# A change to a kernel

A Trainium2 kernel in raw Bass. Each change is traced through the code before it is run; then its result is given, and at the end why.

## The inputs

From the reference program:

~~~python
D_MODEL = 2048
BATCH = 1
SEQ = 256
DEPTH = 1
PLE_DIM = 256
MIX_WIDTH = D_MODEL
LRU_WIDTH = MIX_WIDTH // 2
LRU_BLOCKS = 16
LRU_BLOCK_DIM = LRU_WIDTH // LRU_BLOCKS
CONV_WIDTH = 4
LRU_C = 8.0
HEAD_DIM = 64
N_HEADS = (MIX_WIDTH - LRU_WIDTH) // HEAD_DIM
N_KV = 4
HEADS_PER_KV = N_HEADS // N_KV
KV_W = N_KV * HEAD_DIM
CMP_LEN = 32
CMP_STRIDE = 16
CMP_HIDDEN = 256
SEL_BLOCK = 64
N_SELECT = 16
N_LOCAL_FORCED = 2
WINDOW = 512
Q_BLOCK = 128
SEL_Q_CHUNK = 32
N_BUCKETS = 32
MAX_DISTANCE = 128
D_FF = 4 * D_MODEL
NORM_EPS = 1e-6
NEG_INF = -1e30
FORCE_SCORE = 1e4
IN_SIZES = (LRU_WIDTH, LRU_WIDTH, N_HEADS * HEAD_DIM, KV_W, KV_W, KV_W, KV_W, KV_W, KV_W, 3 * N_HEADS)
IN_DIM = sum(IN_SIZES)
SPLIT_POINTS = tuple(int(v) for v in np.cumsum(IN_SIZES)[:-1])
DEPTH_2 = 2
N_EVEN = (DEPTH_2 + 1) // 2
N_ODD = DEPTH_2 // 2
SB_HEADS = 8
SB_HEAD_DIM = 128
SB_WIDTH = SB_HEADS * SB_HEAD_DIM
SB_BLOCK = 128
GLA_HEADS = 8
GLA_DK = 64
GLA_DV = 128
GLA_GATE_RANK = 16
def setup_inputs(seed=0):
    out = dict(first_inputs(seed))
    for name, value in second_inputs(seed + 1).items():
        if name != "x":
            out[name + "_2"] = value
    return out
def setup_inputs(seed=0):
    import zlib
    import numpy as np
    out = dict(_drawn_inputs(seed))
    spreads = {}
    factors = {'lru_ba': 8.0,
     'lru_bx': 8.0,
     'cmp_pe_k': 4.219,
     'b_gate_2': 2.683,
     'gla_norm_gain_2': 8.0,
     's5_lambda_re_2': 8.0,
     's5_b_re_2': 2.994,
     's5_b_im_2': 3.067,
     's5_c_re_2': 2.982,
     's5_c_im_2': 3.005}
    for name, (base, spread) in spreads.items():
        noise = np.random.default_rng([zlib.crc32(name.encode()), seed]).standard_normal(out[name].shape)
        drawn = base * np.exp(spread * noise) if base else spread * noise
        out[name] = __import__('jax').numpy.asarray(drawn.astype(out[name].dtype))
    for name, factor in factors.items():
        out[name] = (out[name] * factor).astype(out[name].dtype)
    return out
~~~

## The kernel

This version passes the check below. Parts that the changes do not touch are left out, as marked.

~~~python
import numpy as np
import math
from contextlib import ExitStack
import concourse.bass as bass
from concourse import mybir
F32 = mybir.dt.float32
FR = mybir.dt.float32r
ALU = mybir.AluOpType
ACT = mybir.ActivationFunctionType
AX = mybir.AxisListType
P = 128
T = 256
D = 2048
DT = D // P
# ... lines 15 to 22 left out
ROWS = 32
FF2_GROUPS = (16, 16, 12)
SHORT = FF2_GROUPS[-1] // 2 * P
SBH = 8
LEVELS = 8
def phases(plan):
    out = []
    if "mix1" in plan:
        out += [("in1", 19), ("cmp", 2), ("out1", 8)]
    if "mlp" in plan:
        for g in range(FF1_GROUPS):
            out += [(f"up1_{g}", 8), (f"down1_{g}", 8)]
    if "ple" in plan:
        out += [("proj", 1), ("gate", 8)]
    if "mix2" in plan:
        out += [("in2", 25), ("out2", 8)]
    for s, l in (("ffn0", 0), ("ffn1", 1)):
        if s == "ffn1" and "s5" in plan:
            out += [("glu", 16)]
        if s in plan:
            for g, n in enumerate(FF2_GROUPS):
                out += [(f"up2_{l}_{g}", n), (f"down2_{l}_{g}", 8)]
    at, table = 0, {}
    for name, n in out:
        table[name] = (at, at + n)
        at += n
    return table, at
COLUMNS = [("norm_mix_pre", 16), ("norm_mix_post", 16), ("norm_mlp_pre", 16), ("norm_mlp_post", 16),
           ("gnorm", 16), ("norms2", 128), ("conv_w", 32), ("conv_b", 8), ("lru_ba", 8), ("lru_bx", 8),
           ("lru_lambda", 8), ("pe_k", 16), ("pe_v", 16), ("w2_k", 256), ("w2_v", 128),
           ("b_gate", 4), ("gla_gain", 8), ("any_cmp", 1),
           ("lam_re", 64), ("lam_im", 64), ("log_step", 64)]
COL, NCOL = {}, 0
for _name, _n in COLUMNS:
    COL[_name] = (NCOL, NCOL + _n)
    NCOL += _n
def build(nc, plan, x_t, stream, columns, p_t, lru_w, onehot, rel_bias, toeplitz, sb_mask, gla_masks,
          gate_up, s5_b, s5_bt, s5_c, s5_d, s5_place, powers, out):
    PH, NPAIRS = phases(plan)
    sems = {}
    ctx = ExitStack()
    def sem(name):
        if name not in sems:
            sems[name] = ctx.enter_context(nc.semaphore(name))
        return sems[name]
    BASE = 16640
    def at(name, kib, shape, dtype=F32):
        return nc.alloc_sbuf_tensor_at(name, shape, dtype, offset=BASE + int(kib * KB))
    res = at("res", 0, [P, DT, T])
    act = at("act", 16, [P, DT, 2 * T], FR)
    w_raw = at("w_raw", 48, [P, 4, HALF * P])
    w_hi = at("w_hi", 64, [P, 4, HALF * P], FR)
    w_lo = at("w_lo", 80, [P, 4, HALF * P], FR)
    low = at("low", 96, [P, 2, T])
    ev = at("ev", 98, [P, 2, T])
    fv = at("fv", 100, [P, 2, T])
    sg = at("sg", 102, [P, 2, T])
    rms = at("rms", 104, [P, T])
    ssum = at("ssum", 105, [P, T])
    rstd = at("rstd", 106, [P, T])
    cols = at("cols", 107, [P, NCOL])
    eps_col = at("eps_col", 110.5625, [P, 1])
    lru_c = at("lru_c", 110.59375, [P, LT])
    no_use = at("no_use", 110.65625, [P, 1])
    exp_use = at("exp_use", 110.71875, [P, 1])
# ... lines 88 to 93 stand in the diff
    z = at("z", A, [P, 49, T])
    lru_x = at("lru_x", A + 38, [P, LT, T])
    lru_r = at("lru_r", A + 46, [P, LT, T])
    lru_i = at("lru_i", A + 54, [P, LT, T])
    lru_a = at("lru_a", A + 62, [P, LT, T])
    lru_wt = at("lru_wt", A + 86, [P, 2, LT, HD])
    lam8 = at("lam8", A + 90, [P, 64])
    bias_cmp = at("bias_cmp", A + 74, [P, 2, NH, NCMP])
    fwd_hot = at("fwd_hot", A + 70, [33, 511])
    rev_hot = at("rev_hot", A + 72, [33, 384])
    rel = at("rel", A + 73.5, [33, NH])
    rel_rows = at("rel_rows", A + 76, [NH, 384])
    blk = at("blk", A + 78, [P, 2, 16, NG * NCMP])
    blk_s = at("blk_s", A + 46, [P, 2, 16, 2 * NG * NCMP], FR)
    hid = at("hid", A + 62, [P, 2, 2, NG * NCMP])
    hid_t = at("hid_t", A + 86, [NG * NCMP, 2, T])
    k_cmp = at("k_cmp", A + 63, [P, 2, 2, NCMP])
    v_cmp = at("v_cmp", A + 64, [NCMP, NG * HD])
    v_tok = at("v_tok", A + 65, [P, 2, 2, T])
    g_tok = at("g_tok", A + 69, [P, 2, 48])
    p_cmp = at("p_cmp", A + 38, [P, 2 * NH, NCMP])
    s_first, s_more = at("s_first", A + 40, [P, 2, 2, 384]), at("s_more", A + 88, [P, 2, 2, 384])
    def s_att(hh):
        return (s_first, s_more)[hh // 2 % 2][:, hh % 2, :, :]
    pt_att = at("pt_att", A + 51, [P, 4, 2, 384])
    lru_n = at("lru_n", A + 78, [P, LT, T])
    pt_cmp = at("pt_cmp", A + 46, [NCMP, 2, 2, T])
    stat = at("stat", A + 50, [P, 256])
    bias = at("bias", 16, [P, NH, 384])
    ffn = at("ffn", A, [P, DT, 2 * T], FR)
    y = at("y", A + 38, [P, DT, T])
    sq = at("sq", -3, [P, 3, T])
    pj = at("pj", A, [P, DT, T])
    act_g = at("act_g", A + 54, [P, DT, 2 * T], FR)
    p_s = at("p_s", A + 86, [P, 2, 2 * T], FR)
    p_in = at("p_in", A + 90, [P, 2, T])
    SBQ, SBK, LR, GQ, GK, SBV, GR, GV = 0, 8, 16, 17, 21, 25, 33, 41
    mask_sb = at("mask_sb", A + 50, [P, 384])
    w_gu = at("w_gu", A + 51.5, [16, 512])
    sb_v = at("sb_v", A + 53.5, [P, 2, 1024])
    zs = at("zs", A + 61.5, [P, SBH, 384])
    se = at("se", A + 73.5, [P, SBH, 384])
    gl = at("gl", A + 85.5, [P, 4, T])
    cum = at("cum", A + 89.5, [P, 4, T])
    one_row = at("one_row", A + 93.5, [P, T])
    dec = at("dec", A + SBK, [P, 2, 4 * T])
    lv_home = [A + 73.5, A + 77.5, A + 81.5, A + SBV, A + SBV + 4, A + 61.5, A + 65.5, A + 69.5]
    kq_lv = [at(f"kq_lv{l}", lv_home[l], [P, 4, T]) for l in range(LEVELS)]
    o_rms = at("o_rms", A + 50, [P, 2, T])
    masks = at("masks", A + 53.5, [P, LEVELS - 1, P])
    gn_root = at("gn_root", A + 57, [2, T])
    gn_rstd = at("gn_rstd", A + 58, [2, T])
    row_of = at("row_of", A + 59, [2, 2, P])
    pick = at("pick", A + 60, [P, 3])
    pm = at("pm", A + 85.5, [P, 2, 2, 384])
    v_t = at("v_t", 100, [P, 2, 4, P])
    s5t = at("s5t", -15, [P, 35, 64])
    c_part = at("c_part", -6, [P, 8, 5, 16])
    c_half = at("c_half", A + 34, [P, 2, 32, 16])
    cd = at("cd", A + 54, [P, 2, 64, 5, 16])
    pow_t = at("pow_t", A + 90, [64, 2, 4, P])
    pow_b = [at(f"pow_b{w}", A + 24 + 2 * w, [P, 4, 2, 64]) for w in range(2)]
    b_part = [at(f"b_part{w}", A + 28 + 2 * w, [P, 2, 4, 64]) for w in range(2)]
    lhs_home = [-15, -13, -11, -9, -7, -5, A + 34, A + 36] + [16 + 2 * k for k in range(8)]
    b_lhs = [at(f"b_lhs{k}", lhs_home[k], [P, 2, 4, 64]) for k in range(DT)]
# ... lines 159 to 210 left out
    if "mix1" in plan:
        order += ["in1", "lru", "nsa", "post1"]
    if "mlp" in plan:
        order += ["mlp", "post_mlp"]
    if "mix2" in plan:
        order += ["in2", "post2"]
    if "ffn0" in plan:
        order += ["ffn0", "post_ffn0"]
    if "s5" in plan:
        order += ["s5", "post_s5"]
# ... lines 221 to 228 left out
    adds = [n for n in ["post1", "post_mlp", "gate", "post2", "post_ffn0", "post_s5", "post_ffn1"]
            if n in NORM or n == "gate" and "ple" in plan]
    ADDS = {n: DT * (k + 1) for k, n in enumerate(adds)}
    before = {"in1": 0, "mlp": ADDS.get("post1", 0), "gate": ADDS.get("post_mlp", 0),
              "in2": ADDS.get("gate", 0), "ffn0": ADDS.get("post2", 0), "s5": ADDS.get("post_ffn0", 0),
              "ffn1": ADDS.get("post_s5", 0)}
# ... lines 235 to 247 left out
    for s, sizes, tag in (("mlp", (16,) * FF1_GROUPS, "1_"), ("ffn0", FF2_GROUPS, "2_0_"),
# ... lines 249 to 330 left out
    def _(sp_eng):
# ... lines 332 to 390 left out
    def _(s):
# ... lines 392 to 423 left out
        def norm(name, src, kt, sq_t, width, ready):
            n = NORM[name]
            for k in range(kt if ready else 0):
                s.wait_ge(*ready(k))
                a(sq_t[:, k, :], src[:, k, :], ACT.Square).then_inc(squared, 1)
            s.wait_ge(sum_spread, n + 1)
            a(rms[:, :], m[5][:, 0:T], ACT.Sqrt, bias=eps_col[:, :], scale=1.0 / width).then_inc(root_taken, 1)
# ... lines 431 to 460 left out
        if "mix1" in plan:
# ... lines 462 to 558 left out
            norm("lru", z, 8, lru_n, LT * P, None)
# ... lines 560 to 687 left out
        if "mlp" in plan:
            feed_forward("mlp", "mlp", up1_low, "post1", lambda k: col("norm_mlp_pre", k))
# ... lines 690 to 834 left out
        if "ffn0" in plan:
            feed_forward("ffn0", "ffn0", up2_low, "post2", gain2(0, 2))
# ... lines 837 to 903 left out
        if "ffn1" in plan:
            feed_forward("ffn1", "ffn1", up2_low, "post_s5", gain2(1, 2))
# ... lines 906 to 914 left out
    def _(v):
# ... lines 916 to 936 left out
        def add_residual(post, gain, low_part=None, between=None):
# ... lines 938 to 940 left out
            e.tensor_tensor(rms[:, :].rearrange("p (b q) -> p b q", b=2), ident[:, :].unsqueeze(1).to_broadcast([P, 2, P]),
# ... lines 942 to 972 left out
        def norm(name, src, kt, gain, dst):
            n = NORM[name]
            v.wait_ge(root_taken, n + 1)
            e.reciprocal(rstd[:, :], rms[:, :]).then_inc(rstd_ready, 1)
            v.wait_ge(rstd_ready, n + 1)
            for k in range(kt):
                e.scalar_tensor_tensor(dst[:, k, :], src[:, k, :], gain(k), rstd[:, :],
                                       ALU.mult, ALU.mult).then_inc(scaled, 1)
# ... lines 981 to 1014 left out
        if "mix1" in plan:
# ... lines 1016 to 1183 left out
            norm("nsa", z[:, 8:16, :], 8, lambda k: col("gnorm", 8 + k), z[:, 24:32, :])
# ... lines 1185 to 1339 left out
        if "mlp" in plan:
            feed_forward("mlp", "mlp", up1, "post1", lambda k: col("norm_mix_post", k), lambda k: col("norm_mlp_pre", k))
# ... lines 1342 to 1378 left out
        if "mix2" in plan:
# ... lines 1380 to 1453 left out
            e.tensor_copy(row_of[:, :, :], ident[0:2, 0:2].unsqueeze(2).to_broadcast([2, 2, P])).then_inc(sem("row_of"), 1)
            def selects(it):
                t, part = it // 5, it % 5
                for x in range(2):
                    for hh in range(2):
# ... lines 1459 to 1463 left out
                        if part == 0 and x == 0:
                            if t >= 2:
                                v.wait_ge(sem("go_step"), 2 * t - 2)
                            e.tensor_tensor(now, new, ident[:, :].unsqueeze(1).to_broadcast([P, 2, P]), ALU.mult).then_inc(sem("selected"), 1)
# ... lines 1468 to 1496 left out
        if "ffn0" in plan:
            feed_forward("ffn0", "ffn0", up2, "post2", gain2(0, 1), gain2(0, 2))
# ... lines 1499 to 1574 left out
        if "ffn1" in plan:
            feed_forward("ffn1", "ffn1", up2, "post_s5", gain2(1, 1), gain2(1, 2))
            add_residual("post_ffn1", gain2(1, 3))
    @block.gpsimd
    def _(g):
        e = nc.gpsimd
        e.memset(ones[:, :], 1.0).then_inc(setup, 1)
        e.memset(neg_ones[:, :], -1.0).then_inc(setup, 1)
        e.memset(eps_col[:, :], EPS).then_inc(setup, 1)
        e.memset(ident[:, :], 0.0).then_inc(sem("ident0"), 1)
        g.wait_ge(sem("ident0"), 1)
        e.affine_select(out=ident[:, :], in_=ident[:, :], compare_op=ALU.not_equal, fill=1.0, base=0,
# ... lines 1587 to 1603 left out
        if "mix1" in plan:
# ... lines 1605 to 1607 left out
            square_sum("post1", lambda i, w: None, lambda i, w: (drained, 2 * i + (2 * PH["out1"][0] + w + 1)))
# ... lines 1609 to 1645 left out
        if "mix2" in plan:
# ... lines 1647 to 1672 left out
            square_sum("post2", lambda i, w: None, lambda i, w: (drained, 2 * i + (2 * PH["out2"][0] + w + 1)))
        if "ffn0" in plan:
            feed_forward("ffn0", "ffn0", True)
        if "s5" in plan:
# ... lines 1677 to 1679 left out
            square_sum("post_s5", lambda i, w: None, lambda i, w: (sem("glu_y"), 2 * i + (w + 1)))
# ... lines 1681 to 1683 left out
    def _(pe):
        mm = nc.tensor.matmul
        def unit(i, w, x, kt, n=T, tile_ready=None, two_back=False, lone=False):
# ... lines 1687 to 1691 left out
            hk = kt // 2
# ... lines 1693 to 1704 left out
                last.then_inc(halves_used, 3 if lone and h else 1)
        def first_pair(pre, act=act, squares=True, between=None):
            i = PH[FIRST[pre]][0]
            def add_square(k):
                pe.wait_ge(squared, SQUARED[pre] + k + 1)
                last = mm(m[5][:, 0:T], ones[:, :], y[:, k, :], start=(k == 0), stop=(k == DT - 1))
                if k == DT - 1:
                    last.then_inc(sum_spread, 1)
            for h in range(2):
                pe.wait_ge(lo_ready, 4 * i + (2 + 2 * h if pre == "in1" else 3 + h))
                for k8 in range(HALF):
                    k = HALF * h + k8
                    wt = slice(k8 * P, k8 * P + P)
                    pe.wait_ge(act_ready, DT * ACTS[pre] + k + 1)
                    for w in range(2):
                        mm(m[w][:, :], w_hi[:, 2 * w + h, wt], act[:, k, :], start=(k == 0), stop=False)
                    for w in range(2):
                        last = mm(m[w][:, T:2 * T], w_lo[:, 2 * w + h, wt], act[:, k, 0:T], start=False, stop=(k == DT - 1))
                    if k8 == HALF - 1:
                        last.then_inc(halves_used, 1 + 2 * h)
                    if k and squares:
                        add_square(k - 1)
                    if between:
                        between(k)
            if squares:
                add_square(DT - 1)
        def gemm(name, x, kt, tile_ready, behind=None, entered=None, after_first=None, between=None, quiet=None, lone=False):
            start, end = PH[name]
            if entered:
                first_pair(entered, act_g if entered == "gate" else act, entered not in ("gate", "out1", "out2", "glu"), between)
                if after_first:
                    after_first()
                for w in range(2):
                    unit(start + 1, w, x, kt, two_back=True)
                begin = start + 2
            else:
                unit(start, 0, x, kt, tile_ready=tile_ready)
                if after_first:
                    after_first()
                if behind and not quiet:
                    behind(0)
                unit(start, 1, x, kt)
                if behind and not quiet:
                    behind(1)
                begin = start + 1
            looped = end if not behind else start + quiet if quiet else begin
            if looped > begin:
                with pe.Fori(begin, looped) as i:
                    for w in range(2):
                        unit(i, w, x, kt)
            for i in range(looped, end):
                for w in range(2):
                    if lone and i == end - 1:
                        if w == 0:
                            unit(i, w, x, kt, lone=True)
                            behind(2 * (i - start))
                    else:
                        unit(i, w, x, kt)
                        behind(2 * (i - start) + w)
        x_act = lambda k, a_, b_: act[:, k, a_:b_]
        x_ffn = lambda k, a_, b_: ffn[:, k, a_:b_]
        def s5_slot(u):
            if u == 12:
                pe.wait_ge(sem("s5_ang"), 3)
                for r in range(2):
# ... lines 1770 to 1792 stand in the diff
        if "mix1" in plan:
            pe.wait_ge(sem("hots"), 32)
            def bias_windows(a, b):
                for n in range(a, b):
                    s0 = 352 - 16 * n
                    mm(m[3][:, n * NH:(n + 1) * NH], fwd_hot[:, s0:s0 + 128], rel[:, :], start=True, stop=True)
            bias_windows(0, 10)
            def after_pair():
                bias_windows(10, NCMP + 8)
                pe.wait_ge(sem("rev_hot"), 16)
                mm(m[2][0:NH, 0:384], rel[:, :], rev_hot[:, :], start=True, stop=True).then_inc(sem("setup_mm"), 1)
            def lru_gates(u):
                j = u - 18
                if not 0 <= j < LT:
                    return
                if j == 0:
                    pe.wait_ge(consts, NEARLY)
                    pe.wait_ge(sem("lru_loaded"), 16)
                pe.wait_ge(sem("lru_conv"), 4 * j + 4)
                if j >= 2:
                    pe.wait_ge(sem("lru_sig"), 2 * (j - 1))
                for wx in range(2):
                    for h in range(2):
                        pr = slice(64 * h, 64 * h + 64)
                        last = mm(m[j % 2][pr, wx * T:(wx + 1) * T], lru_wt[pr, wx, j, :], lru_x[pr, j, :], start=True, stop=True)
                last.then_inc(sem("lru_mm"), 1)
            gemm("in1", x_act, 16, act_tile("in1"), behind=lru_gates, entered="in1", after_first=after_pair, quiet=LT, lone=True)
            pe.wait_ge(sem("in1_z"), 37)
            for tb in range(2):
                for at_, tile in enumerate((30, 34)):
                    for f in range(2):
                        last = nc.tensor.transpose(m[2 + tb][:, 256 * at_ + 128 * f:256 * at_ + 128 * f + 128],
                                                   z[:, tile + f, 128 * tb:128 * tb + 128], ident[:, :])
            last.then_inc(sem("tok_mm"), 1)
            def turn_gates():
                pe.wait_ge(sem("gate_sig"), 1)
                for tb in range(2):
                    last = nc.tensor.transpose(m[4][:, 48 * tb:48 * tb + 48], z[0:48, 36, 128 * tb:128 * tb + 128], ident[0:48, 0:48])
                last.then_inc(sem("tok_mm"), 1)
            for kv in range(2):
                pe.wait_ge(sem("blk_ready"), kv + 2)
                i = PH["cmp"][0] + kv
                for q in range(4):
                    pe.wait_ge(lo_ready, 4 * i + q + 1)
                    for n in range(4):
                        k, wt = 4 * q + n, slice(T * n, T * n + T)
                        high, rest = blk_s[:, kv, k, 0:60], blk_s[:, kv, k, 60:120]
                        mm(m[kv][0:60, 0:T], high, w_hi[:, q, wt], start=(k == 0), stop=False)
                        mm(m[kv][0:60, 0:T], high, w_lo[:, q, wt], start=False, stop=False)
                        last = mm(m[kv][0:60, 0:T], rest, w_hi[:, q, wt], start=False, stop=(k == DT - 1))
                    last.then_inc(halves_used, 1)
                    if kv == 0 and q == 0:
                        turn_gates()
            def lru_sum(k0, k1):
                for k in range(k0, k1):
                    pe.wait_ge(squared, SQUARED["lru"] + k + 1)
                    last = mm(m[5][:, 0:T], ones[:, :], lru_n[:, k, :], start=(k == 0), stop=(k == 7))
                if k1 == 8:
                    last.then_inc(sum_spread, 1)
            def pair_scores(j):
                for at_ in range(2):
                    kt = (28, 32)[at_] + j // 4
                    if j:
                        pe.wait_ge(sem("s_bias"), 4 * j - 1 + at_)
                    for h in range(2):
                        pr = slice(64 * h, 64 * h + 64)
                        mm(score_bank[h][at_][:, 128:384], z[pr, 16 + j, 128:256], z[pr, kt, :], start=True, stop=True)
                    for h in range(2):
                        pr = slice(64 * h, 64 * h + 64)
                        mm(score_bank[h][at_][:, 0:128], z[pr, 16 + j, 0:128], z[pr, kt, 0:128], start=True, stop=True).then_inc(sem("s_mm"), 1)
            def turn_hidden(kv):
                pe.wait_ge(sem("tok_cp"), 2)
                pe.wait_ge(sem("hid_ready"), kv + 1)
                for f in range(2):
                    last = nc.tensor.transpose(m[2 + kv][:, 60 * f:60 * f + 60], hid_t[:, kv, 128 * f:128 * f + 128], ident[0:60, 0:60])
# ... lines 1868 to 1879 left out
                    last = mm(m[4][0:NCMP, 64 + 64 * g_:128 + 64 * g_], hid[:, 1, f, g_ * NCMP:(g_ + 1) * NCMP],
                              cols[:, w2v + 64 * f:w2v + 64 * f + 64], start=(f == 0), stop=(f == 1))
            last.then_inc(sem("cmp_mm"), 1)
            lru_sum(2, 8)
            pe.wait_ge(sem("cmp_cp"), 5)
            for b in range(2):
                for j in range(NH // 2):
                    last = mm(m[4][:, 30 * (8 * b + j):30 * (8 * b + j + 1)], z[:, 16 + j, 128 * b:128 * b + 128],
                              k_cmp[:, j // 4, :, :].rearrange("p h n -> p (h n)"), start=True, stop=True)
            last.then_inc(sem("cmp_scores"), 1)
            def cmp_weights(j):
                if j >= 1:
                    pe.wait_ge(sem("pct_cp"), j)
                else:
                    pe.wait_ge(root_taken, NORM["lru"] + 1)
                    pe.wait_ge(sem("cmp_p"), 1)
                for h in range(2):
                    for b in range(2):
                        last = nc.tensor.transpose(m[5][0:NCMP, T * h + 128 * b:T * h + 128 * b + 128],
                                                   p_cmp[:, 16 * b + 2 * j + h, :], ident[:, :])
                last.then_inc(sem("pct_mm"), 1)
            def transposes(hh):
                pe.wait_ge(sem("att_p"), 2 * hh + 2)
                for at_ in range(2):
                    if hh:
                        pe.wait_ge(sem("pt_cp"), 2 * hh + at_ - 1)
                    for n in range(3):
                        last = nc.tensor.transpose(m[2 + at_][:, 128 * n:128 * n + 128], s_att(hh)[:, at_, 128 * n:128 * n + 128], ident[:, :])
                    last.then_inc(sem("pt_mm"), 1)
            def pair_results(j):
                pe.wait_ge(sem("pct_cp"), j + 1)
                if j:
                    pe.wait_ge(sem("o_cp"), j)
                o = [m[4][64 * h:64 * h + 64, :] for h in range(2)]
                head = lambda h: slice(64 * (2 * (j // 4) + h), 64 * (2 * (j // 4) + h) + 64)
                for h in range(2):
                    mm(o[h][:, 0:T], v_cmp[:, head(h)], pt_cmp[:, j % 2, h, :], start=True, stop=False)
                for at_ in range(2):
                    pe.wait_ge(sem("pt_cp"), 2 * (2 * j + 1) + at_ + 1)
                    for h in range(2):
                        mm(o[h][:, 0:T], v_tok[:, 0, at_, head(h)], pt_att[:, (2 * j + h) % 4, at_, 0:T], start=False, stop=False)
                    for h in range(2):
                        last = mm(o[h][:, 128:T], v_tok[:, 1, at_, head(h)], pt_att[:, (2 * j + h) % 4, at_, T:384],
                                  start=False, stop=(at_ == 1))
                        if at_:
                            last.then_inc(sem("pv_mm"), 1)
            def nsa_sum(k0, k1):
                for k in range(k0, k1):
                    pe.wait_ge(squared, SQUARED["nsa"] + k + 1)
                    last = mm(m[5][:, 0:T], ones[:, :], z[:, NSA_SQ[k], :], start=(k == 0), stop=(k == 7))
                if k1 == 8:
                    last.then_inc(sum_spread, 1)
            for it in range(NH + 2):
                if 1 <= it <= NH:
                    if it % 2:
                        cmp_weights(it // 2)
                    transposes(it - 1)
                if it % 2 == 0 and it + 2 < NH:
                    pair_scores(it // 2 + 1)
                if it == NH:
                    pair_results(NH // 2 - 2)
                elif it >= 3 and it % 2 and it != NH - 1:
                    pair_results(it // 2 - 1)
            def nsa_sums(k):
                if k == 0:
                    nsa_sum(0, 7)
# ... lines 1946 to 1953 stand in the diff
                    continue
                gemm(up, x_act, 16, act_tile(name), entered=name if g_ == 0 else None)
                gemm(down, x_ffn, n, lambda k: (f_ready, PRIME + f0 + k + 1), behind=s5_slot if s_ == "ffn0" and g_ == 0 else None)
            if name != "mlp":
                norm("post_" + name)
                spread("post_" + name)
        if "mlp" in plan:
            feed_forward("mlp", "mlp")
        if "ple" in plan:
            pe.wait_ge(sem("p_loaded"), 18)
            i0 = PH["proj"][0]
            for mt in range(DT):
                q = mt // 4
                if mt == 2:
                    norm("post_mlp")
                if mt == 4:
                    spread("post_mlp")
                pe.wait_ge(lo_ready, 4 * i0 + q + 1)
                if mt >= 3:
                    pe.wait_ge(sem("proj_cp"), mt - 2)
                dst = m[2 + mt % 3][:, 0:T]
                for k in range(2):
                    wt = slice((2 * (mt % 4) + k) * P, (2 * (mt % 4) + k + 1) * P)
                    mm(dst, w_hi[:, q, wt], p_s[:, k, 0:T], start=(k == 0), stop=False)
                    mm(dst, w_hi[:, q, wt], p_s[:, k, T:2 * T], start=False, stop=False)
                    last = mm(dst, w_lo[:, q, wt], p_s[:, k, 0:T], start=False, stop=(k == 1))
                last.then_inc(halves_used if mt % 4 == 3 else sem("proj_mm"), 1)
            gemm("gate", lambda k, a_, b_: act_g[:, k, a_:b_], 16, act_tile("gate"), entered="gate")
        if "mix2" in plan:
            def in2_norm():
                pe.wait_ge(sem("in2_sum"), DT)
                mm(m[5][:, 0:T], ones[:, :], ssum[:, :], start=True, stop=False)
                pe.wait_ge(squared, SQUARED["in2"] + DT)
                mm(m[5][:, 0:T], ones[:, :], y[:, DT - 1, :], start=False, stop=True).then_inc(sum_spread, 1)
            def sb_scores(n):
                if n:
                    pe.wait_ge(sem("sb_zs"), 2 * n)
                for j in range(2):
                    h = 2 * n + j
                    mm(m[j][:, 0:T], z[:, SBK + h, 0:128], z[:, SBQ + h, :], start=True, stop=True)
                    mm(m[j][:, T:384], z[:, SBK + h, 128:T], z[:, SBQ + h, 128:T], start=True, stop=True).then_inc(sem("sb_s"), 1)
            def sb_sums(n):
                pe.wait_ge(sem("sb_sp"), n // 2 + 1)
                if n:
                    pe.wait_ge(sem("sb_ex"), 2 * n)
                for j in range(2):
                    h = 2 * n + j
                    mm(m[2 + j][:, 0:T], neg_upper[:, :], se[:, h, 0:T], start=True, stop=False)
                    mm(m[2 + j][:, 128:T], neg_ones[:, :], se[:, h, T:384], start=False, stop=True)
                    mm(m[2 + j][:, T:384], neg_upper[:, :], se[:, h, T:384], start=True, stop=True).then_inc(sem("sb_u"), 1)
            def sb_values(b):
                pe.wait_ge(sem("z_ready"), SBV + 4 * b + 4)
                if b:
                    pe.wait_ge(sem("sbv_cp"), 2)
                else:
                    pe.wait_ge(sem("sb_zs"), 8)
                for tb in range(2):
                    for k in range(4):
                        last = nc.tensor.transpose(m[tb][:, 128 * k:128 * k + 128],
                                                   z[:, SBV + 4 * b + k, 128 * tb:128 * tb + 128], ident[:, :])
                last.then_inc(sem("sbv_mm"), 1)
            def sb_outputs(n):
                pe.wait_ge(sem("sb_w"), n // 2 + 1)
                pe.wait_ge(sem("sbv_cp"), 2 * (n // 2) + 2)
                if n:
                    pe.wait_ge(sem("sb_cp"), 2 * n)
# ... lines 2020 to 2057 left out
                    for tb in range(2):
                        tk = slice(128 * tb, 128 * tb + 128)
                        for hh in range(2):
                            pr = slice(64 * hh, 64 * hh + 64)
                            dst = o[hh][:, T * x + 128 * tb:T * x + 128 * tb + 128]
                            if part == 0 and x == 0:
                                last = mm(dst, z[pr, GK + t, tk], z[pr, GQ + t, tk], start=True, stop=True)
                            else:
                                both = kq_lv[2 * part + x - 1]
                                last = mm(dst, both[pr, t, tk], both[pr, t, tk], start=True, stop=True)
                            if x == 1 and tb == 1:
                                last.then_inc(sem("gs_mm"), 1)
            def gla_values(t):
                pe.wait_ge(sem("z_ready"), 49)
                if t:
                    pe.wait_ge(sem("gv_cp"), t)
                for hh in range(2):
                    for tb in range(2):
                        last = nc.tensor.transpose(bank[0][:, 128 * (2 * hh + tb):128 * (2 * hh + tb) + 128],
                                                   z[:, GV + 2 * t + hh, 128 * tb:128 * tb + 128], ident[:, :])
                last.then_inc(sem("gv_mm"), 1)
            def gla_results(t):
                pe.wait_ge(sem("selected"), 16 * t + 16)
                pe.wait_ge(sem("top_cp"), 2 * t + 2)
                pe.wait_ge(sem("gv_cp"), t + 1)
                if t:
                    pe.wait_ge(sem("go_cp"), 2 * t)
                    pe.wait_ge(sem("gn_rt"), t)
                for hh in range(2):
                    o, w, vt = m[4 + hh], pm[:, t % 2, hh, :], lambda tb: v_t[:, t % 2, 2 * hh + tb, :]
                    mm(o[:, 0:P], vt(0), w[:, 0:P], start=True, stop=False)
                    mm(o[:, P:T], vt(1), w[:, P:T], start=False, stop=False)
                    mm(o[:, P:T], vt(0), w[:, T:384], start=False, stop=True).then_inc(sem("go_step"), 1)
            def gla_sums(t):
                pe.wait_ge(sem("pick"), 2)
                if t:
                    pe.wait_ge(sem("gn_rt"), t)
                for hh in range(2):
                    pe.wait_ge(sem("gn_sq"), 2 * t + hh + 1)
                    last = mm(m[4][0:2, T:2 * T], pick[:, 1 - hh:3 - hh], o_rms[:, hh, :], start=(hh == 0), stop=(hh == 1))
                last.then_inc(sem("gn_mm"), 1)
            def gla_spread(t):
                pe.wait_ge(sem("row_of"), 1)
                pe.wait_ge(sem("gn_rs"), t + 1)
                if t:
                    pe.wait_ge(sem("gn_o"), 2 * t)
                for hh in range(2):
                    mm(spread_to(t, hh), row_of[:, hh, :], gn_rstd[:, :], start=True, stop=True).then_inc(sem("gn_sp"), 1)
            gla_scores(0)
            for it in range(20):
                t, part = it // 5, it % 5
                if it + 1 < 20:
                    gla_scores(it + 1)
                if part == 0:
                    gla_values(t)
                if part == 1 and t:
                    gla_results(t - 1)
                if part == 2 and t:
                    gla_sums(t - 1)
                if part == 4 and t:
                    gla_spread(t - 1)
            gla_results(3)
            def last_pair(k):
                if k == 2:
                    gla_sums(3)
# ... lines 2123 to 2130 stand in the diff
            half_rows = [slice(64 * half, 64 * half + 64) for half in range(2)]
            def place(h, quad, of, done):
                for j in range(4):
                    for i in of:
                        src, k0 = slice(32 * i, 32 * i + 32), 8 * h + 4 * quad
                        last = mm(five[4 * h + i][:, 256 * quad:256 * quad + 256], placing[src, P * j:P * j + P],
                                  u_own[src, k0:k0 + 4, j:T:4], start=(j == 0), stop=(j == 3))
                        if done and j == 3:
                            last.then_inc(sem("u_placed"), 1)
            for k in range(DT):
                if k % 4 == 0 and k:
                    if k == 4:
                        pe.wait_ge(sem("place_in"), 16)
                    place((k - 4) // 8, (k - 4) // 4 % 2, range(4) if k <= 8 else (0, 1), k == 8)
                pe.wait_ge(squared, SQUARED["s5"] + k + 1)
                last = mm(m[5][:, 0:T], ones[:, :], u5_sq[:, k, :], start=(k == 0), stop=(k == DT - 1))
            last.then_inc(sum_spread, 1)
            place(1, 1, (0, 1), True)
            pe.wait_ge(root_taken, NORM["s5"] + 1)
            for i in (2, 3):
                for quad in range(2):
                    place(1, quad, (i,), quad == 1)
            pe.wait_ge(sem("s5_weighted"), 8 + DT)
            for n in range(DT):
                pe.wait_ge(sem("u_scaled"), max(4 * (n // 8) + 4, n + 1 if n < 8 else 0))
                if n >= 8:
                    pe.wait_ge(*inputs_copied(n - 8))
                for i in range(4):
                    for r in range(2):
                        c0 = 128 * i + 64 * r
                        for rows in half_rows:
                            last = mm(five[n % 8][rows, c0:c0 + 64], b_lhs[n][rows, r, i, :], u_quad[rows, 4 * n + i, :], start=True, stop=True)
                last.then_inc(sem("bu_mm"), 1)
            pe.wait_ge(sem("taps_in"), 32)
            for n in range(8):
                pe.wait_ge(*inputs_copied(8 + n))
                into = [five[n][64 * half:64 * half + 16, :].rearrange("p (k d f) -> p k d f", k=8, d=4) for half in range(2)]
                for k in range(8):
                    for r in range(2):
                        for half, rows in enumerate(half_rows):
                            mm(five[n][64 * half:64 * half + 16, 64 * k:64 * k + 64], b_raw[rows, r, 8 * n + k, :],
                               cd[rows, r, 8 * n + k, 0:4, :].rearrange("p d f -> p (d f)"), start=(k == 0 and r == 0), stop=False)
                for half, rows in enumerate(half_rows):
                    last = mm(into[half][:, :, 0, :], ident[rows, 64 * half:64 * half + 16], d_dia[rows, 8 * n:8 * n + 8, :], start=False, stop=True)
                last.then_inc(sem("k_mm"), 1)
            pe.wait_ge(sem("k_moved"), 128)
            for n in range(8):
                pe.wait_ge(sem("k_cp"), 2 * n + 2)
                for k in range(8):
                    for rows in half_rows:
                        last = mm(five[n][rows, 64 * k:64 * k + 64], u_quad[rows, 8 * n + k, :], k_rhs[rows, 8 * n + k, :], start=(k == 0), stop=False)
            last.then_inc(sem("k_mm"), 1)
            def states(n):
                if n < 4:
                    pe.wait_ge(sem("st_turned"), 8 + n + 1)
                else:
                    pe.wait_ge(sem("st_turned"), n + 1)
                    pe.wait_ge(sem("u_scaled"), 8 + len(BY_DVE) + n - 3)
                for k in range(8):
                    for r in range(2):
                        for rows in half_rows:
                            last = mm(five[n][rows, 64 * k:64 * k + 64], turned[n][rows, k, r, :],
                                      cd[rows, r, 8 * n + k, 1:5, :].rearrange("p d f -> p (d f)"), start=False, stop=(k == 7 and r == 1))
                last.then_inc(sem("y5_mm"), 1)
            def back(n):
                pe.wait_ge(sem("y5_gelu"), 2 * n + 2)
                for w in range(2):
                    for p_ in range(4):
                        for half, rows in enumerate(half_rows):
                            last = mm(five[n][rows, 256 * w + 64 * p_:256 * w + 64 * p_ + 64], y5[n % 4][rows, w, p_, :],
                                      ident[rows, 64 * half:64 * half + 64], start=True, stop=True)
                last.then_inc(sem("y5_back"), 1)
            for n in range(4):
                states(n)
            for n in range(4):
                back(n)
            for n in range(4, 8):
                states(n)
            back(4)
            back(5)
            pe.wait_ge(act_ready, DT * ACTS["glu"] + 4)
            def last_turns(k):
# ... lines 2213 to 2220 stand in the diff
def tiles(w):
    k, n = w.shape
    return w.reshape(k // P, P, n // P, P).transpose(2, 1, 0, 3)
def weight_stream(plan, w):
    table, pairs = phases(plan)
    out = np.zeros((pairs * 4, P, HALF, P), np.float32)
    def put(name, units):
        at = table[name][0] * 4
        for u in units:
            kt = u.shape[1] // 2
            out[at, :, 0:kt] = u[:, :kt]
            out[at + 1, :, 0:kt] = u[:, kt:]
            at += 2
        assert at <= table[name][1] * 4
    def pad(a, n):
        full = np.zeros((a.shape[0], n), np.float32)
        full[:, :a.shape[1]] = a
        return full
    if "mix1" in plan:
        put("in1", tiles(pad(w["in1"], 38 * P)))
        put("cmp", np.concatenate([tiles(w[n]).transpose(1, 2, 0, 3).reshape(P, 2, 16, P).transpose(1, 0, 2, 3) for n in ("cmp_k", "cmp_v")]))
        put("out1", tiles(w["out1"]))
    if "mlp" in plan:
        up, down = tiles(w["up1"]), tiles(w["down1"])
        for g in range(FF1_GROUPS):
            put(f"up1_{g}", up[16 * g:16 * g + 16])
            put(f"down1_{g}", down[:, :, 16 * g:16 * g + 16])
    if "ple" in plan:
        pj = tiles(w["proj"])
        put("proj", pj.reshape(2, 8, P, 2, P).transpose(0, 2, 1, 3, 4).reshape(2, P, 16, P))
        put("gate", tiles(w["gate"]))
    if "mix2" in plan:
        t2 = tiles(pad(w["in2"], 50 * P))
        put("in2", t2[np.r_[0:16, 48, 24:32, 16:24, 40:48, 32:40, 49]])
        put("out2", tiles(w["out2"]))
    for s, l in (("ffn0", 0), ("ffn1", 1)):
        if s in plan:
            up, down = tiles(w["up2"][l]), tiles(w["down2"][l])
            n_ff = up.shape[0] // 2
            up = up.reshape(2, n_ff, P, DT, P).transpose(1, 0, 2, 3, 4)
            f = 0
            for g, n in enumerate(FF2_GROUPS):
                put(f"up2_{l}_{g}", up[f:f + n].reshape(2 * n, P, DT, P))
                put(f"down2_{l}_{g}", down[:, :, f:f + n])
                f += n
    if "glu" in table:
        put("glu", tiles(w["glu"]).reshape(2, DT, P, DT, P)[::-1].transpose(1, 0, 2, 3, 4).reshape(2 * DT, P, DT, P))
    return out.reshape(pairs * 4, P, HALF * P)
def bucket(dist):
    n = np.maximum(dist, 0)
    nf = np.maximum(n, 1).astype(np.float32)
    large = 16 + (np.log(nf / 16) / math.log(8) * 16).astype(np.int32)
    return np.where(n < 16, n, np.minimum(large, 31))
def one_hot(dist):
    out = np.zeros((33, len(dist)), np.float32)
    ahead = dist < 0
    out[bucket(dist), np.arange(len(dist))] = ~ahead
    out[32] = ahead
    return out
PLAN = ("mix1", "mlp", "ple", "mix2", "ffn0", "s5", "ffn1")
def kernel(plan=PLAN, **inputs):
    import concourse.bacc as bacc
    from concourse.bass_utils import run_bass_kernel_spmd as run
    a = {k: np.asarray(v) for k, v in inputs.items()}
    heads = [4 * (2 * gp + half) + r for gp in range(2) for r in range(4) for half in range(2)]
# ... lines 2286 to 2356 left out
~~~

## The check

Each version is built for the chip and then run in the instruction-level simulator with its race detector on. The run must end, and the outputs must be finite and agree with the reference within bounds. A version can fail by a data race, a semaphore race, a deadlock, NaN or inf, wrong values, a read of memory that it has not written, or a refusal by the build. The simulator fills memory that was never written with NaN and refuses most reads of bytes that still belong to an earlier tile.

## Change 1, to the kernel above

~~~diff
--- before.py
+++ after.py
@@ -88,6 +88,7 @@
     counted = at("counted", 110.6875, [P, 2])
     ident = at("ident", 110.75, [P, P])
     ones = at("ones", 111.25, [P, P])
+    busy_rhs = at("busy_rhs", 111.25, [P, 2 * P])
     neg_ones = at("neg_ones", 111.75, [P, P])
     neg_upper = at("neg_upper", 112.25, [P, P])
     A = 112.75
@@ -1770,23 +1771,29 @@
                     for j, n in enumerate((21, 19, 11)):
                         last = nc.tensor.transpose(m[2 + r][0:64, 128 * j:128 * j + 128], s5t[:, n + r, :], ident[:, :])
                 last.then_inc(sem("s5_ang"), 1)
-        def norm(name, squares=None, kt=DT):
+        def keep_busy(n):
+            for _ in range(n):
+                mm(m[3][:, 0:2 * P], ones[:, :], busy_rhs[:, :], start=True, stop=True)
+        def norm(name, squares=None, kt=DT, fill=0):
             if squares is None:
                 pe.wait_ge(y_squares, YSQ[name] + 2 * (DT - 1) + 1)
                 for tb in range(2):
                     mm(m[5][:, tb:tb + 1], ssum[:, 128 * tb:128 * tb + 128], ones[:, 0:1], start=(tb == 0), stop=False)
+                keep_busy(fill)
                 pe.wait_ge(last_square, POSTS.index(name) + 1)
                 for tb in range(2):
                     last = mm(m[5][:, tb:tb + 1], sq[:, 2, 128 * tb:128 * tb + 128], ones[:, 0:1], start=False, stop=(tb == 1))
                 last.then_inc(sum_spread, 1)
+                keep_busy(fill)
                 return
             for k in range(kt):
                 pe.wait_ge(squared, SQUARED[name] + k + 1)
                 last = mm(m[5][:, 0:T], ones[:, :], squares[:, k, :], start=(k == 0), stop=(k == kt - 1))
             last.then_inc(sum_spread, 1)
-        def spread(name):
+        def spread(name, fill=0):
             pe.wait_ge(rstd_ready, NORM[name] + 1)
             mm(bank[0][:, 0:T], ones[:, :], rms[:, :], start=True, stop=True).then_inc(sem("rstd_spread"), 1)
+            keep_busy(fill)
         def act_tile(name):
             return lambda k: (act_ready, DT * ACTS[name] + k + 1)
         pe.wait_ge(setup, 5)
@@ -1946,8 +1953,8 @@
                 if k == 1:
                     nsa_sum(7, 8)
             gemm("out1", x_act, 16, act_tile("out1"), entered="out1", between=nsa_sums)
-            norm("post1")
-            spread("post1")
+            norm("post1", fill=2)
+            spread("post1", fill=6)
         def feed_forward(layer, name):
             for (s_, g_, n, up, down, f0, y0) in GROUPS:
                 if s_ != layer:
@@ -2123,8 +2130,8 @@
                 if k == 6:
                     gla_spread(3)
             gemm("out2", x_act, 16, act_tile("out2"), entered="out2", between=last_pair)
-            norm("post2")
-            spread("post2")
+            norm("post2", fill=2)
+            spread("post2", fill=6)
         if "ffn0" in plan:
             feed_forward("ffn0", "ffn0")
         if "s5" in plan:
@@ -2213,8 +2220,8 @@
                 if k in (0, 2):
                     back(6 + k // 2)
             gemm("glu", x_act, 16, act_tile("glu"), entered="glu", between=last_turns)
-            norm("post_s5")
-            spread("post_s5")
+            norm("post_s5", fill=2)
+            spread("post_s5", fill=6)
         if "ffn1" in plan:
             feed_forward("ffn1", "ffn1")
     ctx.close()
~~~

### Trace

1. The diff in order.
   - A new SBUF name `busy_rhs` at 111.25 KiB, shape [P, 2 * P], F32.
   - A new helper `keep_busy(n)`: n matmuls into `m[3][:, 0:256]`, stationary `ones`, moving `busy_rhs`, no semaphore.
   - `norm` gains `fill`, with `keep_busy` between the two halves of the m[5] group and after `sum_spread`.
   - `spread` gains `fill`, after the `rstd_spread` matmul.
   - Three call pairs (post1, post2, post_s5) pass 2 and 6.

2. Bytes of `busy_rhs`. 256 fp32 are 1024 bytes, so it spans 111.25 to 112.25 KiB. `ones` is 512 bytes at 111.25 and `neg_ones` 512 bytes at 111.75. The new name ends exactly where `neg_upper` begins, so no space is added. Overlapping names are ordinary here: `y` at A + 38 lies on `z`.

3. Who writes those bytes? `e.memset(ones[:, :], 1.0).then_inc(setup, 1)` and `e.memset(neg_ones[:, :], -1.0).then_inc(setup, 1)`, on gpsimd. The PE runs `pe.wait_ge(setup, 5)` before any of its phases. Three increments of `setup` are printed; the remaining ones are in lines left out. If the total is 5, the wait covers both memsets. The old code also reads `neg_ones` in `sb_sums`, but that is later than post1, so it does not itself close post1. By post1 the PE has also waited on `consts`, `act_ready` and many others, and the two memsets are the first instructions of the gpsimd stream. Values are 1 and -1, finite, and no printed later tensor covers 111.25 to 112.25: `v_t` ends at 104 KiB and A starts at 112.75.

4. Is the operand legal? Both inputs are F32 in SBUF with 128 partitions; the output is 256 fp32 columns, 1 KiB, inside one 2 KiB bank. The moving width is below 512. `start=True, stop=True` on each fill matmul makes every one overwrite.

5. Does the fill disturb the open group in m[5]? The group starts at tb = 0 with `start=(tb == 0)`, and the second half adds with `start=False`. The Trainium skill's PSUM page limits what a first matmul clears to the output's own bank and quadrants. m[3] is another bank, so the written bits of m[5] columns 0 and 1 survive.

6. Semaphores. In `norm`, `last` is still the m[5] matmul when `last.then_inc(sum_spread, 1)` runs. In `spread` the increment remains on the spread matmul. The fills neither increment nor wait, so every count is unchanged and no cycle can arise from them.

7. Could `bank[0]`, which `spread` writes and the Vector engine then reads, be m[3]? The definition is left out. In the passing `ple` code, `spread("post_mlp")` runs at mt = 4, and the same trip then writes `m[2 + mt % 3]` = m[3], waiting only for `proj_cp` 2 and `lo_ready`. Were these one bank, the spread value would be overwritten with no wait on its reader. They must be distinct. The four `score_bank` banks, used beside m[2] to m[5], fit the same picture of six m banks and two others.

8. Does `unit` use m[3], so that a fill lands on an undrained result? The body is left out. `first_pair` uses m[0] and m[1]. In proj, mt = 0 and mt = 1 write m[2] and m[3] directly after the last mlp gemm with no `drained` wait, and `s5_slot` transposes into m[2 + r] between units. So the undrained last out1, out2 or glu units are not in m[3].

9. post1: who last read m[3]? `transposes(hh)` writes `m[2 + at_]`, copied out under `pt_cp`. Trips of `it`: 0 issues no result, 3 issues `pair_results(0)`, 9 issues `pair_results(3)`, 15 none, 16 `pair_results(6)`, 17 `pair_results(7)`. That last one waits `pt_cp` at 2 * 15 + 0 + 1 = 31 and then 32, which is every copy of 16 heads times 2. All m[3] readers are finished on the PE's own knowledge before out1 begins. The fill meets no reader.

10. post2: `sb_sums` used m[2 + j], then the gla scores used banks chosen in left-out lines. `gla_results(3)` waits `selected` 64 and `top_cp` 8. Per t that is 8 selected blocks for each of 2 halves, plus 2 top copies: all nine score products, so every score reader is waited for. `spread_to(3, hh)` may be m[3]; its definition is unseen. It is written at k = 6 of `first_pair("out2")`, and its readers normalise heads 6 and 7, whose tiles out2 consumes. The same `first_pair` then waits `act_ready` for k = 7 through 15, so tiles fed by that spread must exist before the gemm ends. Those waits order the reads before the fill.

11. post_s5: `five` covers eight banks, so some `five[n]` is m[3]. The last writes are `back(n)`, with `back(6)` and `back(7)` at k = 0 and 2 of glu. Each n yields two tiles (w = 0, 1), giving 16 tiles. `first_pair` waits `act_ready` up to `DT * ACTS["glu"] + 16`, the whole set. The readers that turned m[3] into act tiles are therefore complete. glu results do not drain from m[3], as in step 8.

12. After the fills, who writes or reads m[3] next? proj at mt = 1 after mlp, `s5_slot` in ffn0, and nothing printed in ffn1. All these are PE writes with start or transposes. The TensorE page says matmuls start and complete in program order, so they land after the fill, and their readers wait on them. The fill is never itself read.

13. Is there an SBUF overwrite hazard from the new reads? `ones` and `neg_ones` are never written again in the printed lines. `sq` and `ssum` get no new readers, and `norm`'s later reads still follow their own waits. Delay alone changes no order.

14. Weighing. The riskiest access is the fill write to m[3] after out2 and glu, where bank maps are unseen; the `act_ready` waits through k = 15 in `first_pair` close it, and for post1 the `pt_cp` 32 wait does. The residual doubt is the hidden `spread_to`, the unseen `setup` total and unseen readers. No fault was found; the forecast is a pass. The fill keeps the array active but leaves the results intact, so this is a real version and not a stub.

Verdict before the run: it passes the check (chance of passing: 91 in 100).

### Result

The version read memory that it had not written, or went out of bounds.

~~~text
RuntimeError: Attempt to read data for sbuf tensor busy_rhs_69 (id: 26) accessed memory that's potentially conflicting with
  - ones_68 (line 70, 
~~~

## Trying a fix

The message, cut after "(line 70, ", says that a read of `busy_rhs_69` (id 26) touched memory that conflicts with `ones_68`. `busy_rhs` is placed at 111.25 KiB with 256 fp32 columns, 1024 bytes, over `ones` and `neg_ones` of 512 bytes each. The gpsimd memsets write under those two names; nothing writes `busy_rhs`. `keep_busy` then reads it as the moving operand, first from `norm("post1", fill=2)`. Step 3 asked who wrote the bytes, but not under which name. The other printed overlaps, such as `y` on `z`, are not evidence for reading one tensor's contents through another. The repair must stream 256 columns from a tensor written under its own name. Two 128-column matmuls from `ones` do this without moving the constants or touching left-out uses, and `busy_rhs` then has no other reader and goes.

~~~diff
--- before.py
+++ after.py
@@ -89,5 +89,4 @@
     ident = at("ident", 110.75, [P, P])
     ones = at("ones", 111.25, [P, P])
-    busy_rhs = at("busy_rhs", 111.25, [P, 2 * P])
     neg_ones = at("neg_ones", 111.75, [P, P])
     neg_upper = at("neg_upper", 112.25, [P, P])
@@ -1774,5 +1773,6 @@
         def keep_busy(n):
             for _ in range(n):
-                mm(m[3][:, 0:2 * P], ones[:, :], busy_rhs[:, :], start=True, stop=True)
+                for half in range(2):
+                    mm(m[3][:, P * half:P * half + P], ones[:, :], ones[:, :], start=True, stop=True)
         def norm(name, squares=None, kt=DT, fill=0):
             if squares is None:
~~~

Every fill now reads only `ones`, which the same matmuls in `norm` and `spread` already read, so no aliased name remains. Both halves land in columns 0 to 255 of `m[3]`; the second start clears only written bits there, and no fill result is read. Semaphore counts and SBUF space are unchanged. The first fault stopped the run before the `m[3]` writes after out2 and glu were fully tested, so a hidden reader through `spread_to` or `five` is the remaining risk, likely small. Chance of passing: 88 in 100.

The patched version passed the check.

The run confirms that streaming `ones[:, :]` twice per fill satisfies the check, on a simulator and not on a chip. The patch cures the fault that the check reports: no read of the two constants through a second name remains. Other overlapping names stay in the kernel. Each start also clears the written bits of the whole bank `m[3]`, not of the 256 columns alone; no printed accumulation group is open there across a fill. Each fill still covers 256 columns but takes two matmuls, and the -1.0 half is given up. The pass found no conflict on `m[3]`, where the forecast leaned on left-out lines.

## Why change 1 failed

The rule comes from the stated check and the message: most reads, this one among them, must go through the name that last wrote the bytes. Before the change the printed matmuls read `ones` and `neg_ones` each under its own name, the name its memset wrote, so the rule held for them.

A chip has no tensor names. By the code the moving operand would be 1.0 and -1.0, and the sums over 128 partitions would put 128.0 and -128.0 into m[3] columns that the printed lines never read before a fresh write, so only the checker is seen to object (not run on a chip).

The trace in hindsight. The forecast was wrong. Step 2 computed the overlap correctly and then dismissed it: "Overlapping names are ordinary here: `y` at A + 38 lies on `z`." That comparison assumed that sharing an address and reading another name's bytes are the same thing. For a read through the new name, an overlay of that kind meets this rule when the new name is written before it is read, with no write under another name in between.

Step 3 asked "Who writes those bytes?" and then tested only order and finiteness, not the name. Its own answer, two memsets under other names, already showed the failure under the check's stated rule against reading bytes of an earlier tile.

Step 14 called the m[3] write the riskiest access, though the new SBUF read was. The bank and semaphore work is not contradicted: the patched version keeps fills in m[3] at the same places and over the same 256 columns. Recounting `pt_cp` gives 31 and 32, as step 9 says.

To carry over. When a change adds a second SBUF name over live tensors, find a write through that very name that covers the bytes before they are read, with no write under another name in between. For most reads, finite, ordered bytes written under the old names do not satisfy this simulator.
